# A change to a kernel

A Trainium2 kernel in Tile for eight cores. Each change is traced through the code before it is run; then its result is given, and at the end why.

## The inputs

From the reference program:

~~~python
D_MODEL = 1024
BATCH = 1
SEQ = 512
DEPTH = 1
CTX_LEN = 256
GRID_W = 64
N_ATTN_HEADS = 16
QK_NOPE_DIM = 64
QK_ROPE_DIM = 32
V_HEAD_DIM = 64
Q_LORA_RANK = 384
KV_LORA_RANK = 256
ROPE_THETA = 10000.0
Q_BLOCK = 128
ATTN_SCALE = (QK_NOPE_DIM + QK_ROPE_DIM) ** -0.5
N_SSD_HEADS = 16
SSD_HEAD_DIM = 64
SSD_GROUPS = 2
HEADS_PER_GROUP = N_SSD_HEADS // SSD_GROUPS
SSD_STATE = 128
SSD_CONV = 5
SSD_CHUNK = 128
D_INNER = N_SSD_HEADS * SSD_HEAD_DIM
GN = SSD_GROUPS * SSD_STATE
XBC_WIDTH = D_INNER + 2 * GN
ATTN_WIDTH = N_ATTN_HEADS * V_HEAD_DIM
MIX_WIDTH = ATTN_WIDTH + D_INNER
D_FF = 2816
FFN_CONV = 3
N_MOD = 6
EPS = 1e-6
IN_SPLITS = (Q_LORA_RANK, KV_LORA_RANK, QK_ROPE_DIM, D_INNER, XBC_WIDTH, 2 * N_SSD_HEADS)
IN_WIDTH = sum(IN_SPLITS)
IN_OFFSETS = tuple(int(o) for o in np.cumsum(IN_SPLITS)[:-1])
kernel_name = "hybrid_mla_ssd_diffusion_layer"
~~~

The reference program's inputs, by name, type and shape, before any split over the cores:

~~~text
x: bfloat16 [1, 512, 1024]
c: bfloat16 [1, 1024]
ctx: bfloat16 [1, 256, 1024]
c_ctx: bfloat16 [1024]
w_mod: bfloat16 [1, 1024, 6144]
b_mod: bfloat16 [1, 6144]
mix_pre_norm: bfloat16 [1, 1024]
mix_post_norm: bfloat16 [1, 1024]
w_in: bfloat16 [1, 1024, 3264]
q_norm: bfloat16 [1, 384]
w_q_up: bfloat16 [1, 384, 1536]
kv_norm: bfloat16 [1, 256]
w_kv_up: bfloat16 [1, 256, 2048]
ssd_conv_w: bfloat16 [1, 5, 1536]
ssd_conv_b: bfloat16 [1, 1536]
ssd_a_log: bfloat16 [1, 2, 16]
ssd_dt_bias: bfloat16 [1, 2, 16]
ssd_d: bfloat16 [1, 16]
ssd_norm: bfloat16 [1, 1024]
w_out: bfloat16 [1, 2048, 1024]
ffn_pre_norm: bfloat16 [1, 1024]
ffn_post_norm: bfloat16 [1, 1024]
w_up: bfloat16 [1, 1024, 5632]
ffn_conv_w: bfloat16 [1, 3, 2816]
ffn_conv_b: bfloat16 [1, 2816]
w_down: bfloat16 [1, 2816, 1024]
~~~

## The kernel

This version passes the check below. Parts that the changes do not touch are left out, as marked.

~~~python
from contextlib import ExitStack
import ml_dtypes
import numpy as np
import concourse.bass as bass
from concourse import mybir
BF = mybir.dt.bfloat16
F32 = mybir.dt.float32
AF = mybir.ActivationFunctionType
ALU = mybir.AluOpType
AXX = mybir.AxisListType.X
GROUPS = [list(range(8))]
AX = ("core_a", "core_b", "hbm")
EPS = 1e-6
ATTN_SCALE = 96 ** -0.5
SET_LNEXP = "natural_log_exp_and_others"
SET_SILU = "silu_and_others"
SET_GELU = "gelu_and_others"
def input_shard_spec():
    return {
        "c": (None, AX),
        "c_ctx": (AX,),
        "w_mod": (None, AX, None),
    }
PERM = {"woS", "woA", "wu", "xr", "cst", "ones", "eps", "one1", "st", "va", "vb", "junk", "m25", "gcol", "s1", "Gb0", "Gb1", "dgF",
        "pair", "gpad", "fcw", "fcb", "snv", "ssdG", "ssdW", "atG"}
SHARE = {"PT0": "g0", "PT1": "g1", "xt0": "g0", "xt1": "g1", "sqk": "sq", "sqq": "sq"}
C_I, C_TRF, C_TRB, C_SLF, C_SLB, C_MNF, C_MNB, C_NI, C_PAIR, C_NTF, C_NTB = [128 * i for i in range(11)]
C_N = 128 * 11
def _const_pack():
    i = np.arange(128)
    r, c = i[:, None], i[None, :]
    m = np.zeros((128, C_N), np.float32)
    m[:, C_I:C_I + 128] = r == c
# ... lines 34 to 44 left out
def _rope_pack():
    t = np.arange(512)
    row, col = (t // 64).astype(np.float32), (t % 64).astype(np.float32)
    inv = (10000.0 ** (-np.arange(0, 16, 2, dtype=np.float32) / 16)).astype(np.float32)
    ar, ac = row[:, None] * inv, col[:, None] * inv
    ang = np.concatenate([ar, ar, ac, ac], -1).T
    m = np.zeros((128, 1024), np.float32)
    m[0:64, 0:512] = 1.0
    m[64:96, 0:512] = np.cos(ang)
    m[96:128, 0:512] = np.sin(ang)
    m[64:96, 512:1024] = np.sin(ang)
    return m.astype(ml_dtypes.bfloat16)
def _sel_pack():
    m = np.zeros((8, 32, 4), np.float32)
    for r in range(8):
        for d in range(2):
            for g in range(2):
                m[r, d * 16 + g * 8 + r, d * 2 + g] = 1.0
    return m
def kernel(tc, ins, outs):
    nc = tc.nc
    out = outs[0]
    V, S, P, T, SP = nc.vector, nc.scalar, nc.gpsimd, nc.tensor, nc.sync
    es = ExitStack()
    with es:
# ... lines 70 to 74 left out
        def tl(name, shape, dt=BF):
            if name in SHARE:
                return cur[0].tile(shape, dt, name=name, tag=SHARE[name])
            return (sb if name in PERM else cur[0]).tile(shape, dt, name=name)
        def pt1(name, dt=F32):
            return ps1.tile([128, 512] if dt == F32 else [128, 1024], dt, name=name, tag="p1")
        def pt2(name, dt=F32):
            return ps2.tile([128, 1024] if dt == F32 else [128, 2048], dt, name=name, tag="p2")
        es.enter_context(tc.manual_schedule(engines={mybir.EngineType.Activation, mybir.EngineType.DVE, mybir.EngineType.PE, mybir.EngineType.Pool, mybir.EngineType.SP}))
        S.preload_act_table_set(SET_LNEXP)
        SZ = [128, 128, 96]
        wm0 = tl("wm0", [128, 2048])
        hM = tl("hM", [128, 8, 512])
        hC = tl("hC", [128, 8, 256])
        wA = tl("wA", [128, 8, 128])
        wB = tl("wB", [128, 8, 128])
        wX = tl("wX", [128, 8, 128])
        wZ = tl("wZ", [128, 8, 128])
        preBC = tl("preBC", [128, 776])
        preX = tl("preX", [128, 776])
        dgX = tl("dgX", [128, 5, 128])
        dgB = tl("dgB", [128, 5, 32])
        ckvS = tl("ckvS", [32, 768])
        cqS = tl("cqS", [48, 512])
        sB = tl("sB", [128, 768])
        sC = tl("sC", [128, 512])
        krt = tl("krt", [128, 2, 512])
        dtS = tl("dtS", [128, 768], F32)
        m01g = tl("m01g", [128, 8, 32], F32)
        m01s = tl("m01s", [128, 32], F32)
        wm1 = tl("wm1", [128, 4096])
        xts = [tl(f"xt{i}", [128, 3, 1024]) for i in range(2)]
        def xt(t):
            return xts[t // 3][:, t % 3, :]
        cT = tl("cT", [128, 2])
        cst = tl("cst", [128, C_N])
        va_rows = tl("va_rows", [56, 128])
        vb_rows = tl("vb_rows", [37, 128])
        ctab = nc.inline_tensor(_const_pack(), name="ctab")
        SP.dma_start(out=cT[:, 0:1], in_=ins["c"].rearrange("o k -> k o"))
        SP.dma_start(out=cT[:, 1:2], in_=ins["c_ctx"].rearrange("(k o) -> k o", o=1))
        SP.dma_start(out=va_rows[0:48, :], in_=ins["b_mod"][0].rearrange("(a b) -> a b", b=128))
        SP.dma_start(out=va_rows[48:56, :], in_=ins["mix_pre_norm"][0].rearrange("(a b) -> a b", b=128))
        SP.dma_start(out=wm0[:], in_=ins["w_mod"][0, :, 0:2048])
        SP.dma_start(out=xt(0), in_=ins["x"][0, 0:128, :])
        SP.dma_start(out=cst[:, 0:128], in_=ctab[:, 0:128])
        SP.dma_start(out=xt(1), in_=ins["x"][0, 128:256, :])
        for t in (2, 3):
            SP.dma_start(out=xt(t), in_=ins["x"][0, 128 * t:128 * t + 128, :])
        for t in (4, 5):
            SP.dma_start(out=xt(t), in_=ins["ctx"][0, 128 * t - 512:128 * t - 384, :])
        pid = SP.partition_id()
        wi = ins["w_in"][0].rearrange("(k p) c -> p k c", p=128)
        SP.dma_start(out=wA[:, :, 64:96], in_=wi[:, :, 640:672])
        SP.dma_start(out=wA[:, :, 0:32], in_=wi[:, :, bass.ds(pid * 32 + 384, 32)])
        SP.dma_start(out=wA[:, :, 32:64], in_=wi[:, :, bass.ds(pid * 32 + 2720, 32)])
        SP.dma_start(out=wA[:, :, 96:128], in_=wi[:, :, 3232:3264])
        SP.dma_start(out=wB[:, :, 0:48], in_=wi[:, :, bass.ds(pid * 48, 48)])
        SP.dma_start(out=wB[:, :, 96:128], in_=wi[:, :, bass.ds(pid * 32 + 2976, 32)])
        for g in range(2):
            SP.dma_start(out=wX[:, :, 64 * g:64 * g + 64], in_=wi[:, :, bass.ds(pid * 64 + 1696 + 512 * g, 64)])
        rope = tl("rope", [128, 1024])
        rtab = nc.inline_tensor(_rope_pack(), name="rtab")
        SP.dma_start(out=rope[:], in_=rtab[:, :])
        for g in range(2):
            SP.dma_start(out=wZ[:, :, 64 * g:64 * g + 64], in_=wi[:, :, bass.ds(pid * 64 + 672 + 512 * g, 64)])
        wkv_raw = tl("wkv_raw", [128, 2, 256])
        wkvv = ins["w_kv_up"][0].rearrange("(r j p) c -> r j p c", r=8, j=2)
        for j in range(2):
            SP.dma_start(out=wkv_raw[:, j, :], in_=wkvv[:, j, :, bass.ds(pid * 256, 256)])
        wq_raw = tl("wq_raw", [128, 3, 192])
        wqv = ins["w_q_up"][0].rearrange("(r j p) c -> r j p c", r=8, j=3)
        for j in range(3):
            SP.dma_start(out=wq_raw[:, j, :], in_=wqv[:, j, :, bass.ds(pid * 192, 192)])
        SP.dma_start(out=cst[:, 128:C_N], in_=ctab[:, 128:C_N])
        woS = tl("woS", [128, 8, 1024])
        woA = tl("woA", [128, 8, 1024])
        wu = tl("wu", [128, 8, 704])
        ident = cst[:, C_I:C_I + 128]
        ones = tl("ones", [128, 512])
        eps = tl("eps", [128, 1], F32)
        one1 = tl("one1", [128, 1], F32)
        gpad = tl("gpad", [128, 3, 514])
        vx = tl("vx", [128, 6, 2, 128])
        kT = [tl(f"kT{h}", [97, 768]) for h in range(2)]
        qT = [tl(f"qT{h}", [97, 512]) for h in range(2)]
        V.memset(ones[:], 1.0)
        V.memset(eps[:], EPS)
        V.memset(one1[:], 1.0)
        def warm(n, w=512):
            pdum = pt1("pdum")
            for i in range(n):
                T.matmul(pdum[:, 0:w], lhsT=ones[:, 0:128], rhs=ones[:, 0:w], start=True, stop=True)
        warm(11)
        junk = tl("junk", [128, 1024])
        junkV = tl("junkV", [128, 1024])
        st = tl("st", [128, 16], F32)
        rs = tl("rs", [128, 32], F32)
        ce = tl("ce", [128, 2], F32)
        cs = tl("cs", [128, 2])
        cw5 = tl("cw5", [6, 192])
        hvr = tl("hvr", [1, 12])
        sel = tl("sel", [128, 4], F32)
        ppid = P.partition_id()
        pA = pt2("pA")
        block1 = tc.collective(replica_groups=GROUPS, shared_outs=[m01g[:]], sems=1)
        cc = block1.__enter__()
        S.activation(out=ce[:], in_=cT[:], func=AF.Exp, scale=-1.0)
        V.tensor_scalar(out=ce[:], in0=ce[:], scalar1=1.0, scalar2=None, op0=ALU.add)
        V.reciprocal(ce[:], ce[:])
        V.tensor_tensor(cs[:], ce[:], cT[:], op=ALU.mult)
        pm = pt1("pm")
        for j in range(16):
            T.matmul(pm[:, 2 * j:2 * j + 2], lhsT=wm0[:, 128 * j:128 * j + 128], rhs=cs[:], start=True, stop=True)
        T.matmul(pm[:, 64:120], lhsT=va_rows[:], rhs=ident[0:56, 0:56], start=True, stop=True)
        va = tl("va", [128, 56], F32)
        vb = tl("vb", [128, 37], F32)
        bm, n_mixpre = va[:, 0:48], va[:, 48:56]
        n_ffnpre, n_mixpost, n_ffnpost, qnv, snv = (vb[:, a:a + n] for a, n in ((0, 8), (8, 8), (16, 8), (24, 5), (29, 8)))
        S.activation(out=junk[:], in_=xt(0), func=AF.Square, accum_out=rs[:, 0:1])
        V.tensor_copy(m01s[:], pm[:, 0:32])
        V.tensor_copy(va[:], pm[:, 64:120])
        inc = cc.remote_dma_broadcast_einops(m01g[:], m01s[:], remote_sem=cc.sems[0], repeat="R p f -> S p R f")
        cc.wait_inc(cc.sems[0], inc, acquire=[m01g[:]])
        scw, scb = ins["ssd_conv_w"][0], ins["ssd_conv_b"]
        for a, w, m, o in ((128, 32, 32, 1024), (160, 32, 32, 1280), (0, 64, 64, 0), (64, 64, 64, 512)):
            P.dma_start(out=cw5[0:5, a:a + w], in_=scw[:, bass.ds(ppid * m + o, w)])
            P.dma_start(out=cw5[5:6, a:a + w], in_=scb[0:1, bass.ds(ppid * m + o, w)])
        P.memset(wB[:, :, 48:64], 0.0)
        for t0 in (0, 16):
            P.tensor_scalar(out=wB[:, :, 64 + t0:72 + t0], in0=wA[:, :, 72 + t0:80 + t0], scalar1=-1.0, scalar2=None, op0=ALU.mult)
            P.tensor_copy(wB[:, :, 72 + t0:80 + t0], wA[:, :, 64 + t0:72 + t0])
        block1.__exit__(None, None, None)
        ckvG = tl("ckvG", [128, 2, 768])
        cqG = tl("cqG", [128, 3, 512])
        BG = tl("BG", [128, 2, 768])
        CG = tl("CG", [128, 2, 512])
# ... lines 212 to 215 left out
        P.dma_start(out=sel[96:128, :], in_=seltab[bass.ds(ppid, 1), :, :].rearrange("o a b -> (o a) b"))
        dtb = ins["ssd_dt_bias"][0].rearrange("d (g r) -> r d g", g=2)
        alg = ins["ssd_a_log"][0].rearrange("d (g r) -> r d g", g=2)
        dsk = ins["ssd_d"].rearrange("o (g r) -> r o g", g=2)
        with nc.allow_non_contiguous_dma(reason="small"):
            P.dma_start(out=hvr[:, 0:4].rearrange("p (o d g) -> p o d g", o=1, g=2), in_=dtb[bass.ds(ppid, 1), :, :].unsqueeze(0))
            P.dma_start(out=hvr[:, 4:8].rearrange("p (o d g) -> p o d g", o=1, g=2), in_=alg[bass.ds(ppid, 1), :, :].unsqueeze(0))
            P.dma_start(out=hvr[:, 8:10], in_=dsk[bass.ds(ppid, 1), 0, :])
        for n, k in enumerate(("ffn_pre_norm", "mix_post_norm", "ffn_post_norm")):
            P.dma_start(out=vb_rows[8 * n:8 * n + 8, :], in_=ins[k][0].rearrange("(a b) -> a b", b=128))
        P.dma_start(out=vb_rows[24:27, :].rearrange("j (r p) -> j r p", r=8), in_=ins["q_norm"][0].rearrange("(r j p) -> j r p", r=8, j=3))
        P.dma_start(out=vb_rows[27:29, :].rearrange("j (r p) -> j r p", r=8), in_=ins["kv_norm"][0].rearrange("(r j p) -> j r p", r=8, j=2))
        P.dma_start(out=vb_rows[29:37, :].rearrange("r (g p) -> r g p", g=2), in_=ins["ssd_norm"][0].rearrange("(g r p) -> r g p", g=2, r=8))
        for h in range(2):
            P.memset(kT[h][96:97, :], 1.0)
        P.memset(vx[:], 1.0)
        for t in (preBC, preX):
            for a, b in ((0, 2), (514, 518), (774, 776)):
                P.memset(t[:, a:b], 0.0)
        P.memset(gpad[:, :, 0:1], 0.0)
        P.memset(gpad[:, :, 513:514], 0.0)
        xb = [pt1(f"xb{i}", BF) for i in range(4)]
        xk = [xb[k // 2][:, 512 * (k % 2):512 * (k % 2) + 512] for k in range(8)]
        KO = [0, 2, 1, 3, 4, 6, 5, 7]
        pC = pt2("pC", BF)
        ck = [pC[:, 256 * k:256 * k + 256] for k in range(8)]
        def sq_split(t):
            a = 18 + 2 * t
            S.activation(out=junk[:, 0:512], in_=xt(t)[:, 0:512], func=AF.Square, accum_out=rs[:, a:a + 1])
            V.tensor_tensor_reduce(out=junkV[:, 0:512], in0=xt(t)[:, 512:1024], in1=xt(t)[:, 512:1024], scale=1.0, scalar=0.0,
                                   op0=ALU.mult, op1=ALU.add, accum_out=rs[:, a + 1:a + 2])
            V.tensor_tensor(rs[:, t:t + 1], rs[:, a:a + 1], rs[:, a + 1:a + 2], op=ALU.add)
        def rstd(t, n=1):
            S.activation(out=rs[:, 6 + t:6 + t + n], in_=rs[:, t:t + n], func=AF.Ln, scale=1.0 / 1024, bias=eps[:])
            S.activation(out=rs[:, 12 + t:12 + t + n], in_=rs[:, 6 + t:6 + t + n], func=AF.Exp, scale=-0.5)
            for e in range(t, t + n):
                V.tensor_scalar(out=xt(e), in0=xt(e), scalar1=rs[:, 12 + e:13 + e], scalar2=None, op0=ALU.mult)
        def xtr(e):
            for k in range(8):
                dst = xk[k][:, 128 * e:128 * e + 128] if e < 4 else ck[k][:, 128 * e - 512:128 * e - 384]
                T.transpose(dst, xt(e)[:, 128 * k:128 * k + 128], ident)
        def warm_A(n):
            for i in range(n):
                T.matmul(pA[:, 0:512], lhsT=ones[:, 0:128], rhs=ones[:], start=True, stop=True)
        warm_A(4)
        rstd(0)
        xtr(0)
        warm_A(4)
        sq_split(1)
        sq_split(2)
        rstd(1)
        xtr(1)
        warm_A(3)
        sq_split(3)
        rstd(2)
        xtr(2)
        warm_A(3)
        rstd(3)
        xtr(3)
        sq_split(4)
        sq_split(5)
        rstd(4, 2)
        warm_A(4)
        xtr(4)
        xtr(5)
        warm_A(4)
        m01 = tl("m01", [128, 16, 2], F32)
        sc = tl("sc", [128, 8, 2], F32)
        V.tensor_reduce(m01[:].rearrange("p a b -> p (a b)"), m01g[:].rearrange("p r j -> p j r"), axis=AXX, op=ALU.add)
        V.tensor_tensor(m01[:], m01[:], bm[:, 0:16].unsqueeze(2).to_broadcast([128, 16, 2]), op=ALU.add)
        V.scalar_tensor_tensor(out=sc[:], in0=m01[:, 8:16, :], scalar=1.0, in1=n_mixpre.unsqueeze(2).to_broadcast([128, 8, 2]),
                               op0=ALU.add, op1=ALU.mult)
        def modul(eng, o, i, k, e):
            if eng is S:
                S.activation(out=o, in_=i, func=AF.Identity, scale=sc[:, k, e:e + 1], bias=m01[:, k, e:e + 1])
            else:
                V.tensor_scalar(out=o, in0=i, scalar1=sc[:, k, e:e + 1], scalar2=m01[:, k, e:e + 1], op0=ALU.mult, op1=ALU.add)
        pB = None
        for n, k in enumerate(KO):
            modul((S, V)[n % 2], hM[:, k, :], xk[k], k, 0)
        for k in range(8):
            modul((S, V)[k // 4], hC[:, k, :], ck[k], k, 1)
        pB = pt1("pB")
        pcw = pt1("pcw")
        T.matmul(pcw[:, 0:6], lhsT=cw5[:, 0:128], rhs=ident[0:6, 0:6], start=True, stop=True)
        for q, a in ((32, 128), (64, 128), (96, 160)):
            T.matmul(pcw[q:q + 32, 8:14], lhsT=cw5[:, a:a + 32], rhs=ident[0:6, 0:6], start=True, stop=True)
        T.matmul(pcw[:, 16:26], lhsT=ones[0:1, 0:128], rhs=hvr[:, 0:10], start=True, stop=True)
        T.matmul(pcw[:, 32:69], lhsT=vb_rows[:], rhs=ident[0:37, 0:37], start=True, stop=True)
        for n, k in enumerate(KO):
            T.matmul(pA[:, 0:512], lhsT=wA[:, k, :], rhs=hM[:, k, :], start=(n == 0), stop=(n == 7))
            T.matmul(pB[:], lhsT=wB[:, k, :], rhs=hM[:, k, :], start=(n == 0), stop=(n == 7))
        cwX = tl("cwX", [128, 6], F32)
        cwB = tl("cwB", [128, 6], F32)
        hv = tl("hv", [128, 3, 4], F32)
        V.tensor_copy(cwX[:], pcw[:, 0:6])
        for q, n in ((32, 32), (64, 64)):
            V.tensor_copy(cwB[q:q + n, :], pcw[q:q + n, 8:14])
        V.tensor_copy(hv[:].rearrange("p a b -> p (a b)")[:, 0:10], pcw[:, 16:26])
        V.tensor_copy(vb[:], pcw[:, 32:69])
        for k in range(8):
            T.matmul(pA[:, 512:768], lhsT=wA[:, k, :], rhs=hC[:, k, :], start=(k == 0), stop=(k == 7))
        S.activation(out=preBC[96:128, 2:514], in_=pB[96:128, :], func=AF.Copy)
        S.activation(out=cqS[:], in_=pB[0:48, :], func=AF.Copy)
        V.tensor_copy(preBC[32:64, 2:514], pA[32:64, 0:512])
        for q in (32, 96):
            P.tensor_tensor(dgB[q:q + 32, :, :], ident[q:q + 32, q:q + 32].unsqueeze(1).to_broadcast([32, 5, 32]),
                            cwB[q:q + 32, 0:5].unsqueeze(2).to_broadcast([32, 5, 32]), op=ALU.mult)
        P.tensor_tensor(dgX[:], ident.unsqueeze(1).to_broadcast([128, 5, 128]), cwX[:, 0:5].unsqueeze(2).to_broadcast([128, 5, 128]), op=ALU.mult)
        pX = pt2("pX")
        for k in range(8):
            T.matmul(pX[:, 512:768], lhsT=wX[:, k, :], rhs=hC[:, k, :], start=(k == 0), stop=(k == 7))
        V.tensor_copy(preBC[32:64, 518:774], pA[32:64, 512:768])
        V.tensor_copy(ckvS[:], pA[0:32, 0:768])
        S.preload_act_table_set(SET_SILU)
        pcBC = pt1("pcBC")
        for k in range(5):
            T.matmul(pcBC[32:64, :], lhsT=dgB[32:64, k, :], rhs=preBC[32:64, k:k + 512], start=(k == 0), stop=(k == 4))
            T.matmul(pcBC[96:128, :], lhsT=dgB[96:128, k, :], rhs=preBC[96:128, k:k + 512], start=(k == 0), stop=(k == 4))
        for k in range(5):
            T.matmul(pcBC[64:96, 0:256], lhsT=dgB[32:64, k, :], rhs=preBC[32:64, 516 + k:772 + k], start=(k == 0), stop=(k == 4))
        for k in range(8):
            T.matmul(pX[:, 0:512], lhsT=wX[:, k, :], rhs=hM[:, k, :], start=(k == 0), stop=(k == 7))
        S.activation(out=sB[32:64, 0:512], in_=pcBC[32:64, :], func=AF.Silu, bias=cwB[32:64, 5:6])
        S.activation(out=sC[96:128, :], in_=pcBC[96:128, :], func=AF.Silu, bias=cwB[96:128, 5:6])
        S.activation(out=sB[32:64, 512:768], in_=pcBC[64:96, 0:256], func=AF.Silu, bias=cwB[64:96, 5:6])
        V.tensor_tensor(krt[64:96, 1, :], pB[64:96, :], rope[64:96, 512:1024], op=ALU.mult)
        V.tensor_copy(preX[:, 2:514], pX[:, 0:512])
        V.tensor_copy(preX[:, 518:774], pX[:, 512:768])
        V.tensor_tensor(krt[64:96, 0, :], pA[64:96, 0:512], rope[64:96, 0:512], op=ALU.mult)
        V.tensor_copy(kT[0][64:96, 512:768], pA[64:96, 512:768])
        pZ = pt1("pZ")
        for k in range(8):
            T.matmul(pZ[:], lhsT=wZ[:, k, :], rhs=hM[:, k, :], start=(k == 0), stop=(k == 7))
        TOK = [512, 640, 0, 128, 256, 384]
        pxc = pt2("pxc")
        for k in range(5):
            T.matmul(pxc[:, 0:512], lhsT=dgX[:, k, :], rhs=preX[:, k:k + 512], start=(k == 0), stop=(k == 4))
            T.matmul(pxc[:, 512:768], lhsT=dgX[:, k, :], rhs=preX[:, 516 + k:772 + k], start=(k == 0), stop=(k == 4))
        TOK = [512, 640, 0, 128, 256, 384]
        xsF = tl("xsF", [128, 768])
        sz = tl("sz", [128, 512])
        S.activation(out=sz[:], in_=pZ[:], func=AF.Silu)
        S.activation(out=xsF[:], in_=pxc[:, 0:768], func=AF.Silu, bias=cwX[:, 5:6])
        S.preload_act_table_set(SET_LNEXP)
        S.activation(out=dtS[96:128, :], in_=pA[96:128, 0:768], func=AF.Copy)
        xs = tl("xs", [128, 6, 128])
        u = tl("u", [128, 6, 4], F32)
        na = tl("na", [128, 6, 4], F32)
        dt = tl("dt", [128, 6, 4], F32)
        aB = tl("aB", [128, 6, 4])
        eA = tl("eA", [128, 4], F32)
        dec = tl("dec", [128, 36], F32)
        dtd = tl("dtd", [128, 2, 6, 2], F32)
        dtot = dec[:, 24:36].rearrange("p (c d) -> p c d", d=2)
        xd = [tl(f"xd{d}", [128, 4, 2, 64]) for d in range(2)]
        xdd = [tl(f"xdd{d}", [128, 6, 2, 64]) for d in range(2)]
        xsv = xs[:].rearrange("p c (g e) -> p c g e", g=2)
        dI = tl("dI", [128, 2, 128])
        for n, (dst, src, j) in enumerate(((cqG, cqS[:], 3), (ckvG, ckvS[:], 2), (BG, sB[32:64, :], 2), (CG, sC[96:128, :], 2))):
            inc = cc.remote_dma_broadcast_einops(dst[:], src, remote_sem=cc.sems[n], repeat="R (j p) f -> S (R p) j f", sizes={"j": j})
            cc.wait_inc(cc.sems[n], inc, acquire=[dst[:]])
        P.tensor_tensor(kT[0][64:96, 0:512], krt[64:96, 0, :], krt[64:96, 1, :], op=ALU.add)
        P.tensor_copy(kT[1][64:96, :], kT[0][64:96, :])
        for q in range(2):
            P.dma_start(out=wm1[:, 2048 * q:2048 * q + 2048], in_=ins["w_mod"][0, :, 2048 + 2048 * q:4096 + 2048 * q])
        for g in range(2):
            P.dma_start(out=woS[64 * g:64 * g + 64, :, :],
                        in_=ins["w_out"][0, 1024 + 512 * g:1536 + 512 * g, :].rearrange("(r p) c -> p r c", p=64))
        for h in range(2):
            P.dma_start(out=woA[:, 4 * h:4 * h + 4, :],
                        in_=ins["w_out"][0, 512 * h:512 * h + 512, :].rearrange("(r p) c -> p r c", p=128))
        xr = tl("xr", [128, 512])
        for h in range(2):
            P.dma_start(out=xr[64 * h:64 * h + 64, :], in_=ins["x"][0, bass.ds(ppid * 64, 64), 512 * h:512 * h + 512])
        wq = tl("wq", [128, 3, 2, 128])
        wqr = wq_raw[:].rearrange("p j (h c) -> p j h c", h=2)
        nqn = tl("nqn", [128, 5], F32)
        wkv = tl("wkv", [128, 2, 2, 128])
        for j in range(2):
            V.tensor_scalar(out=wkv[:, j, :, :].rearrange("p e (h c) -> p e h c", h=2),
                            in0=wkv_raw[:, j, :].rearrange("p (h e c) -> p e h c", h=2, e=2), scalar1=qnv[:, 3 + j:4 + j], scalar2=None, op0=ALU.mult)
        V.tensor_scalar(out=nqn[:], in0=qnv, scalar1=-1.0, scalar2=None, op0=ALU.mult)
        for j in range(3):
            V.tensor_scalar(out=wq[:, j, :, 0:96], in0=wqr[:, j, :, :], scalar1=qnv[:, j:j + 1], scalar2=None, op0=ALU.mult)
            rin = wqr[:, j, :, 64:96].rearrange("p h (t s e) -> p h t s e", t=2, s=2)
            rout = wq[:, j, :, 96:128].rearrange("p h (t s e) -> p h t s e", t=2, s=2)
            V.tensor_scalar(out=rout[:, :, :, 0, :], in0=rin[:, :, :, 1, :], scalar1=nqn[:, j:j + 1], scalar2=None, op0=ALU.mult)
            V.tensor_scalar(out=rout[:, :, :, 1, :], in0=rin[:, :, :, 0, :], scalar1=qnv[:, j:j + 1], scalar2=None, op0=ALU.mult)
        sqk = tl("sqk", [128, 2, 768])
        V.tensor_tensor(sqk[:], ckvG[:], ckvG[:], op=ALU.mult)
        sqq = tl("sqq", [128, 3, 512])
        V.tensor_tensor(sqq[:], cqG[:], cqG[:], op=ALU.mult)
        pk2 = pt2("pk2")
        for j in range(2):
            T.matmul(pk2[:, 0:512], lhsT=ones[:, 0:128], rhs=sqk[:, j, 0:512], start=(j == 0), stop=(j == 1))
            T.matmul(pk2[:, 512:768], lhsT=ones[:, 0:128], rhs=sqk[:, j, 512:768], start=(j == 0), stop=(j == 1))
        pxt = pt1("pxt", BF)
        for c in range(6):
            T.transpose(pxt[:, 128 * c:128 * c + 128], xsF[:, TOK[c]:TOK[c] + 128], ident)
        pq2 = pt1("pq2")
        for j in range(3):
            T.matmul(pq2[:], lhsT=ones[:, 0:128], rhs=sqq[:, j, :], start=(j == 0), stop=(j == 2))
        pd = pt1("pd")
        for c in range(6):
            T.matmul(pd[:, 4 * c:4 * c + 4], lhsT=dtS[96:128, TOK[c]:TOK[c] + 128], rhs=sel[96:128, :], start=True, stop=True)
        rk32 = tl("rk32", [128, 768], F32)
        rk = tl("rk", [128, 768])
        S.activation(out=rk32[:], in_=pk2[:, 0:768], func=AF.Ln, scale=1.0 / 256, bias=eps[:])
        S.activation(out=rk[:], in_=rk32[:], func=AF.Exp, scale=-0.5)
        V.tensor_tensor(u[:], pd[:, 0:24].rearrange("p (c q) -> p c q", q=4), hv[:, 0:1, :].to_broadcast([128, 6, 4]), op=ALU.add)
        V.scalar_tensor_tensor(out=na[:], in0=u[:], scalar=-1.0, in1=u[:], op0=ALU.mult, op1=ALU.min)
        S.activation(out=eA[:], in_=hv[:, 1, :], func=AF.Exp)
        S.activation(out=na[:], in_=na[:], func=AF.Exp)
        S.activation(out=na[:], in_=na[:], func=AF.Ln, bias=one1[:])
        V.tensor_copy(xs[:].rearrange("p c d -> p (c d)"), pxt[:, 0:768])
        V.scalar_tensor_tensor(out=dt[:], in0=u[:], scalar=0.0, in1=na[:], op0=ALU.max, op1=ALU.add)
        V.scalar_tensor_tensor(out=aB[:], in0=dt[:], scalar=-1.0, in1=eA[:].unsqueeze(1).to_broadcast([128, 6, 4]), op0=ALU.mult, op1=ALU.mult)
        rq32 = tl("rq32", [128, 512], F32)
        rq = tl("rq", [128, 512])
        S.activation(out=rq32[:], in_=pq2[:], func=AF.Ln, scale=1.0 / 384, bias=eps[:])
        S.activation(out=rq[:], in_=rq32[:], func=AF.Exp, scale=-0.5)
        ckn = tl("ckn", [128, 2, 768])
        V.tensor_tensor(ckn[:], ckvG[:], rk[:].unsqueeze(1).to_broadcast([128, 2, 768]), op=ALU.mult)
        qtab = tl("qtab", [128, 512])
        V.tensor_tensor(qtab[:], rq[:], rope[:, 0:512], op=ALU.mult)
        pdc = pt1("pdc")
        aF, aBk = aB[:, :, 0:2], aB[:, :, 2:4]
        T.matmul(pdc[:, 0:12], lhsT=cst[:, C_SLF:C_SLF + 128], rhs=aF, start=True, stop=True)
        T.matmul(pdc[:, 12:24], lhsT=cst[:, C_SLB:C_SLB + 128], rhs=aBk, start=True, stop=True)
        aV = aB[:].rearrange("p c (d g) -> p c d g", g=2)
        for g in range(2):
            T.matmul(pdc[64 * g:64 * g + 64, 24:36], lhsT=ones[:, 0:64], rhs=aV[:, :, :, g], start=True, stop=True)
        BTk = tl("BTk", [128, 6, 2, 128])
        pbt = pt2("pbt", BF)
        for c in range(6):
            for j in range(2):
                n = 2 * c + j
                T.transpose(pbt[:, 128 * n:128 * n + 128], BG[:, j, TOK[c]:TOK[c] + 128], ident)
        BTf = BTk[:].rearrange("p c j n -> p (c j n)")
        S.activation(out=BTf[:], in_=pbt[:, 0:1536], func=AF.Copy)
        S.activation(out=dec[:], in_=pdc[:, 0:36], func=AF.Exp)
        for d in range(2):
            V.tensor_tensor(dtd[:, d, :, :], dec[:, 12 * d:12 * d + 12].rearrange("p (c g) -> p c g", g=2), dt[:, :, 2 * d:2 * d + 2], op=ALU.mult)
        W = [[tl(f"W{d}{g}", [128, 512]) for g in range(2)] for d in range(2)]
        E = [tl(f"E{d}", [128, 512]) for d in range(2)]
        TR, NT, MN = (C_TRF, C_TRB), (C_NTF, C_NTB), (C_MNF, C_MNB)
        def seg_mm(d, g):
            tr, nt, mn = (cst[:, q[d]:q[d] + 128] for q in (TR, NT, MN))
            pw = pt1("pw")
            T.matmul(pw[:], lhsT=ident, rhs=mn.unsqueeze(1).to_broadcast([128, 4, 128]), start=True, stop=False)
            for c in range(4):
                q = 2 * d + g
                acol = aB[:, 2 + c, q:q + 1]
                o = pw[:, 128 * c:128 * c + 128]
                T.matmul(o, lhsT=acol.to_broadcast([128, 128]), rhs=tr, start=False, stop=False)
                T.matmul(o, lhsT=nt, rhs=acol.to_broadcast([128, 128]), start=False, stop=(c == 3))
            return pw
        def cum_mm(d):
            pe = pt1("pe")
            tr = cst[:, TR[d]:TR[d] + 128]
            for c in range(4):
                for g in range(2):
                    T.matmul(pe[64 * g:64 * g + 64, 128 * c:128 * c + 128], lhsT=aB[:, 2 + c, 2 * d + g:2 * d + g + 1].to_broadcast([128, 64]),
                             rhs=tr, start=True, stop=True)
            return pe
        def exp_to(dst, src):
            S.activation(out=dst[:], in_=src[:], func=AF.Exp)
        pk = pt2("pk")
        for j in range(2):
            T.matmul(pk[:, 0:512], lhsT=wkv[:, j, 0, :], rhs=ckn[:, j, 0:512], start=(j == 0), stop=(j == 1))
            T.matmul(pk[:, 512:768], lhsT=wkv[:, j, 0, :], rhs=ckn[:, j, 512:768], start=(j == 0), stop=(j == 1))
        S.activation(out=kT[0][0:64, :], in_=pk[0:64, 0:768], func=AF.Copy)
        qt2 = tl("qt2", [128, 2, 512])
        def queries(h):
            pq = pt1("pq")
            for j in range(3):
                T.matmul(pq[:], lhsT=wq[:, j, h, :], rhs=cqG[:, j, :], start=(j == 0), stop=(j == 2))
            V.tensor_tensor(qT[h][0:96, :], pq[0:96, :], qtab[0:96, :], op=ALU.mult)
            V.tensor_tensor(qt2[64:96, h, :], pq[96:128, :], qtab[96:128, :], op=ALU.mult)
            V.tensor_tensor(qT[h][64:96, :], qT[h][64:96, :], qt2[64:96, h, :], op=ALU.add)
        def mk_xdd(eng, d):
            eng.tensor_tensor(xdd[d][:], xsv, dtd[:, d, :, :].unsqueeze(3).to_broadcast([128, 6, 2, 64]), op=ALU.mult)
        for d in range(2):
            P.tensor_tensor(xd[d][:], xsv[:, 2:6], dt[:, 2:6, 2 * d:2 * d + 2].unsqueeze(3).to_broadcast([128, 4, 2, 64]), op=ALU.mult)
# ... lines 501 to 503 left out
        def score_max(h, qt):
            pss = pt2("pss")
            T.matmul(pss[:, 0:512], lhsT=qT[h][0:96, 128 * qt:128 * qt + 128], rhs=kT[h][0:96, 0:512], start=True, stop=True)
            T.matmul(pss[:, 512:768], lhsT=qT[h][0:96, 128 * qt:128 * qt + 128], rhs=kT[h][0:96, 512:768], start=True, stop=True)
            V.reduce_max(mx[:, h, qt:qt + 1], pss[:, 0:768], axis=AXX)
        def negm(h):
            pmr = pt1("pmr")
            for qt in range(4):
                T.matmul(pmr[96:97, 128 * qt:128 * qt + 128], lhsT=mx[:, h, qt:qt + 1], rhs=cst[:, C_NI:C_NI + 128], start=True, stop=True)
            S.activation(out=qT[h][96:97, :], in_=pmr[96:97, :], func=AF.Copy)
        queries(0)
        pv = pt2("pv")
        for c in range(6):
            for j in range(2):
# ... lines 518 to 520 left out
        def cbs(g):
            pcb = pt1("pcb")
            gs = slice(64 * g, 64 * g + 64)
            for c in range(4):
                for j in range(2):
                    T.matmul(pcb[:, 128 * c:128 * c + 128], lhsT=BG[gs, j, 128 * c:128 * c + 128], rhs=CG[gs, j, 128 * c:128 * c + 128],
                             start=(j == 0), stop=(j == 1))
            S.activation(out=cb[g][:], in_=pcb[:], func=AF.Copy)
        exp_to(E[0], cum_mm(0))
        S.activation(out=vx[:, :, 0, 0:64], in_=pvv[:, :, 0, :], func=AF.Copy)
        S.activation(out=vx[:, :, 1, 64:128], in_=pvv[:, :, 1, :], func=AF.Copy)
        score_max(0, 0)
        score_max(0, 1)
        S.activation(out=kT[1][0:64, :], in_=pk[64:128, 0:768], func=AF.Copy)
        exp_to(W[0][0], seg_mm(0, 0))
        cbs(0)
# ... lines 537 to 540 left out
        CE = [tl(f"CE{d}", [128, 2, 512]) for d in range(2)]
        def mk_ce(eng, d):
            eng.tensor_tensor(CE[d][:], CG[:], E[d][:].unsqueeze(1).to_broadcast([128, 2, 512]), op=ALU.mult)
        mk_ce(P, 0)
        for g in range(2):
            P.tensor_tensor(W[0][g][:], W[0][g][:], cb[g][:], op=ALU.mult)
        for g in range(2):
            P.tensor_scalar(out=dI[:, g, :], in0=ident, scalar1=hv[:, 2, g:g + 1], scalar2=None, op0=ALU.mult)
        queries(1)
        negm(0)
# ... lines 551 to 554 left out
        for j in range(32):
            T.matmul(pm2[:, j:j + 1], lhsT=wm1[:, 128 * j:128 * j + 128], rhs=cs[:, 0:1], start=True, stop=True)
        V.tensor_copy(m25s[:], pm2[:, 0:32])
        inc = cc.remote_dma_broadcast_einops(m25g[:], m25s[:], remote_sem=cc.sems[4], repeat="R p f -> S p R f")
        cc.wait_inc(cc.sems[4], inc, acquire=[m25g[:]])
        block2.__exit__(None, None, None)
        wuv = ins["w_up"][0].rearrange("(k p) c -> p k c", p=128)
        for h in range(2):
            P.dma_start(out=wu[:, :, 352 * h:352 * h + 352], in_=wuv[:, :, bass.ds(ppid * 352 + 2816 * h, 352)])
        fcw = tl("fcw", [128, 3, 3])
        fcb = tl("fcb", [128, 3])
        fw = ins["ffn_conv_w"][0].rearrange("k c -> c k")
        fb = ins["ffn_conv_b"][0].rearrange("(c o) -> c o", o=1)
        with nc.allow_non_contiguous_dma(reason="small"):
            for i in range(3):
                SP.dma_start(out=fcw[0:SZ[i], i, :], in_=fw[bass.ds(pid * 352 + 128 * i, SZ[i]), :])
                SP.dma_start(out=fcb[0:SZ[i], i:i + 1], in_=fb[bass.ds(pid * 352 + 128 * i, SZ[i]), :])
        PT = [tl(f"PT{h}", [128, 6, 512]) for h in range(2)]
        atS = tl("atS", [128, 512])
        rec = tl("rec", [128, 2, 512], F32)
        def prob1(h, c):
            pst = pt1("pst1")
            T.matmul(pst[:], lhsT=kT[h][:, 128 * c:128 * c + 128], rhs=qT[h][:], start=True, stop=True)
            S.activation(out=PT[h][:, c, :], in_=pst[:], func=AF.Exp, scale=ATTN_SCALE)
        def prob2(h, c2):
            pst = pt2("pst")
            for e in range(2):
                c = 2 * c2 + e
                T.matmul(pst[:, 512 * e:512 * e + 512], lhsT=kT[h][:, 128 * c:128 * c + 128], rhs=qT[h][:], start=True, stop=True)
            S.activation(out=PT[h][:, 2 * c2:2 * c2 + 2, :].rearrange("p a b -> p (a b)"), in_=pst[:], func=AF.Exp, scale=ATTN_SCALE)
        def pv_out(h, po):
            for c in range(6):
                T.matmul(po[:], lhsT=vx[:, c, h, :], rhs=PT[h][:, c, :], start=(c == 0), stop=(c == 5))
        def finish_head(h, po):
            num = slice(64 * h, 64 * h + 64)
            den = slice(64 - 64 * h, 128 - 64 * h)
            S.activation(out=rec[num, 0, :], in_=po[den, :], func=AF.Ln)
            S.activation(out=rec[num, 1, :], in_=rec[num, 0, :], func=AF.Exp, scale=-1.0)
            V.tensor_tensor(atS[num, :], po[num, :], rec[num, 1, :], op=ALU.mult)
        score_max(1, 0)
# ... lines 595 to 605 left out
        H = [tl(f"H{d}", [128, 4, 128], F32) for d in range(2)]
        Hb = [tl(f"Hb{d}", [128, 4, 2, 64]) for d in range(2)]
        h0 = [tl(f"h0{d}", [128, 128], F32) for d in range(2)]
        CL = ([0, 1, 2, 3, 4], [1, 0, 5, 4, 3])
        pS5 = pt1("pS5")
        pS = []
        for d in range(2):
            pSd = pt1("pSd")
            pS.append([pSd[:, 128 * n:128 * n + 128] for n in range(4)] + [pS5[:, 128 * d:128 * d + 128]])
            for n, c in enumerate(CL[d]):
                for j in range(2):
                    for g in range(2):
                        T.matmul(pS[d][n][64 * g:64 * g + 64, 64 * j:64 * j + 64],
                                 lhsT=BTk[:, c, j, 64 * g:64 * g + 64], rhs=xdd[d][:, c, g, :], start=True, stop=True)
        def chain(d):
            V.tensor_copy(h0[d][:], pS[d][0])
            prev = h0[d][:]
            for n in range(1, 5):
                nxt = H[d][:, (n - 1 if d == 0 else 4 - n), :]
                V.scalar_tensor_tensor(out=nxt, in0=prev, scalar=dtot[:, CL[d][n], d:d + 1], in1=pS[d][n], op0=ALU.mult, op1=ALU.add)
                prev = nxt
            P.tensor_copy(Hb[d][:].rearrange("p c j e -> p (c j e)"), H[d][:].rearrange("p c e -> p (c e)"))
# ... lines 628 to 637 left out
        py = pt1("py")
# ... lines 639 to 668 left out
        V.scalar_tensor_tensor(out=s1[:], in0=m25[:, 16:24], scalar=1.0, in1=n_ffnpre, op0=ALU.add, op1=ALU.mult)
# ... lines 670 to 701 left out
        S.activation(out=st[:, 3:4], in_=pssd[:, 0:1], func=AF.Ln, scale=1.0 / 1024, bias=eps[:])
        S.activation(out=st[:, 4:5], in_=st[:, 3:4], func=AF.Exp, scale=-0.5)
# ... lines 704 to 708 left out
        V.tensor_scalar(out=mS[:], in0=pmS[:], scalar1=st[:, 4:5], scalar2=None, op0=ALU.mult)
# ... lines 710 to 715 left out
        def rms_col(src, c0):
            S.activation(out=junk[:, 0:512], in_=src, func=AF.Square, accum_out=st[:, c0:c0 + 1])
            pp = pt1("pp")
            T.matmul(pp[:, 0:1], lhsT=pair[:], rhs=st[:, c0:c0 + 1], start=True, stop=True)
            S.activation(out=st[:, c0 + 1:c0 + 2], in_=pp[:, 0:1], func=AF.Ln, scale=1.0 / 1024, bias=eps[:])
            S.activation(out=st[:, c0 + 2:c0 + 3], in_=st[:, c0 + 1:c0 + 2], func=AF.Exp, scale=-0.5)
            return st[:, c0 + 2:c0 + 3]
# ... lines 723 to 726 left out
        V.scalar_tensor_tensor(out=x2[:], in0=mxg[:], scalar=r1, in1=xr[:], op0=ALU.mult, op1=ALU.add)
        r2 = rms_col(x2[:], 8)
        x2n = tl("x2n", [128, 512])
        V.tensor_scalar(out=x2n[:], in0=x2[:], scalar1=r2, scalar2=None, op0=ALU.mult)
# ... lines 731 to 736 left out
        def colb(ap):
            return ap.rearrange("p (h j) -> p j h", h=2).unsqueeze(3).to_broadcast([128, 4, 2, 64])
# ... lines 739 to 746 left out
        def up(pt, i, val):
            n = SZ[i]
            o = 352 * val + 128 * i
            for k in range(8):
                T.matmul(pt[0:n, :], lhsT=wu[:, k, o:o + n], rhs=h2v[:, :, k % 4, k // 4, :], start=(k == 0), stop=(k == 7))
# ... lines 752 to 783 left out
        V.scalar_tensor_tensor(out=yb[:], in0=yo[:], scalar=r3, in1=x2[:], op0=ALU.mult, op1=ALU.add)
# ... lines 785 to 788 left out
        for h, eng in ((0, SP), (1, S)):
            eng.dma_start(out=out[0].rearrange("(r t) c -> t r c", t=64)[:, :, 512 * h:512 * h + 512], in_=oG[64 * h:64 * h + 64, :, :])
~~~

## The check

Each version is built for the chip and then run in the instruction-level simulator with its race detector on. The run must end, and the outputs must be finite and agree with the reference within bounds. A version can fail by a data race, a semaphore race, a deadlock, NaN or inf, wrong values, a read of memory that it has not written, or a refusal by the build. The simulator fills memory that was never written with NaN and refuses most reads of bytes that still belong to an earlier tile. Tile gives a tile its slot at its first write; tiles of one tag take their slots in the order in which the code first writes them, while other ready work may be reordered; a deadlock over slots is found when the kernel is built.

## Change 1, to the kernel above

~~~diff
--- before.py
+++ after.py
@@ -115,8 +115,8 @@
         SP.dma_start(out=cT[:, 1:2], in_=ins["c_ctx"].rearrange("(k o) -> k o", o=1))
         SP.dma_start(out=va_rows[0:48, :], in_=ins["b_mod"][0].rearrange("(a b) -> a b", b=128))
         SP.dma_start(out=va_rows[48:56, :], in_=ins["mix_pre_norm"][0].rearrange("(a b) -> a b", b=128))
+        SP.dma_start(out=xt(0), in_=ins["x"][0, 0:128, :])
         SP.dma_start(out=wm0[:], in_=ins["w_mod"][0, :, 0:2048])
-        SP.dma_start(out=xt(0), in_=ins["x"][0, 0:128, :])
         SP.dma_start(out=cst[:, 0:128], in_=ctab[:, 0:128])
         SP.dma_start(out=xt(1), in_=ins["x"][0, 128:256, :])
         for t in (2, 3):
@@ -176,7 +176,7 @@
         hvr = tl("hvr", [1, 12])
         sel = tl("sel", [128, 4], F32)
         ppid = P.partition_id()
-        pA = pt2("pA")
+        pW = pt2("pW")
         block1 = tc.collective(replica_groups=GROUPS, shared_outs=[m01g[:]], sems=1)
         cc = block1.__enter__()
         S.activation(out=ce[:], in_=cT[:], func=AF.Exp, scale=-1.0)
@@ -239,72 +239,78 @@
         KO = [0, 2, 1, 3, 4, 6, 5, 7]
         pC = pt2("pC", BF)
         ck = [pC[:, 256 * k:256 * k + 256] for k in range(8)]
-        def sq_split(t):
-            a = 18 + 2 * t
-            S.activation(out=junk[:, 0:512], in_=xt(t)[:, 0:512], func=AF.Square, accum_out=rs[:, a:a + 1])
-            V.tensor_tensor_reduce(out=junkV[:, 0:512], in0=xt(t)[:, 512:1024], in1=xt(t)[:, 512:1024], scale=1.0, scalar=0.0,
-                                   op0=ALU.mult, op1=ALU.add, accum_out=rs[:, a + 1:a + 2])
-            V.tensor_tensor(rs[:, t:t + 1], rs[:, a:a + 1], rs[:, a + 1:a + 2], op=ALU.add)
+        def sq(eng, t):
+            if eng is S:
+                S.activation(out=junk[:], in_=xt(t), func=AF.Square, accum_out=rs[:, t:t + 1])
+            else:
+                V.tensor_tensor_reduce(out=junkV[:], in0=xt(t), in1=xt(t), scale=1.0, scalar=0.0, op0=ALU.mult, op1=ALU.add,
+                                       accum_out=rs[:, t:t + 1])
         def rstd(t, n=1):
             S.activation(out=rs[:, 6 + t:6 + t + n], in_=rs[:, t:t + n], func=AF.Ln, scale=1.0 / 1024, bias=eps[:])
             S.activation(out=rs[:, 12 + t:12 + t + n], in_=rs[:, 6 + t:6 + t + n], func=AF.Exp, scale=-0.5)
-            for e in range(t, t + n):
-                V.tensor_scalar(out=xt(e), in0=xt(e), scalar1=rs[:, 12 + e:13 + e], scalar2=None, op0=ALU.mult)
+        def xn(e):
+            V.tensor_scalar(out=xt(e), in0=xt(e), scalar1=rs[:, 12 + e:13 + e], scalar2=None, op0=ALU.mult)
         def xtr(e):
             for k in range(8):
                 dst = xk[k][:, 128 * e:128 * e + 128] if e < 4 else ck[k][:, 128 * e - 512:128 * e - 384]
                 T.transpose(dst, xt(e)[:, 128 * k:128 * k + 128], ident)
         def warm_A(n):
             for i in range(n):
-                T.matmul(pA[:, 0:512], lhsT=ones[:, 0:128], rhs=ones[:], start=True, stop=True)
+                T.matmul(pW[:, 0:512], lhsT=ones[:, 0:128], rhs=ones[:], start=True, stop=True)
         warm_A(4)
         rstd(0)
+        xn(0)
         xtr(0)
-        warm_A(4)
-        sq_split(1)
-        sq_split(2)
-        rstd(1)
+        warm_A(8)
+        sq(V, 1)
+        sq(S, 2)
+        rstd(1, 2)
+        sq(V, 3)
+        sq(S, 4)
+        xn(1)
+        xn(2)
         xtr(1)
-        warm_A(3)
-        sq_split(3)
-        rstd(2)
         xtr(2)
-        warm_A(3)
+        warm_A(5)
         rstd(3)
+        xn(3)
         xtr(3)
-        sq_split(4)
-        sq_split(5)
-        rstd(4, 2)
-        warm_A(4)
-        xtr(4)
-        xtr(5)
-        warm_A(4)
         m01 = tl("m01", [128, 16, 2], F32)
         sc = tl("sc", [128, 8, 2], F32)
         V.tensor_reduce(m01[:].rearrange("p a b -> p (a b)"), m01g[:].rearrange("p r j -> p j r"), axis=AXX, op=ALU.add)
         V.tensor_tensor(m01[:], m01[:], bm[:, 0:16].unsqueeze(2).to_broadcast([128, 16, 2]), op=ALU.add)
         V.scalar_tensor_tensor(out=sc[:], in0=m01[:, 8:16, :], scalar=1.0, in1=n_mixpre.unsqueeze(2).to_broadcast([128, 8, 2]),
                                op0=ALU.add, op1=ALU.mult)
+        sq(S, 5)
+        rstd(4, 2)
+        warm_A(3)
         def modul(eng, o, i, k, e):
             if eng is S:
                 S.activation(out=o, in_=i, func=AF.Identity, scale=sc[:, k, e:e + 1], bias=m01[:, k, e:e + 1])
             else:
                 V.tensor_scalar(out=o, in0=i, scalar1=sc[:, k, e:e + 1], scalar2=m01[:, k, e:e + 1], op0=ALU.mult, op1=ALU.add)
-        pB = None
+        ME = (V, S, V, S, V, S, V, S)
         for n, k in enumerate(KO):
-            modul((S, V)[n % 2], hM[:, k, :], xk[k], k, 0)
-        for k in range(8):
-            modul((S, V)[k // 4], hC[:, k, :], ck[k], k, 1)
+            modul(ME[n], hM[:, k, :], xk[k], k, 0)
+            if n == 3:
+                xn(4)
+                xn(5)
         pB = pt1("pB")
+        pAx = pt1("pAx")
+        pAc = pt1("pAc")
         pcw = pt1("pcw")
         T.matmul(pcw[:, 0:6], lhsT=cw5[:, 0:128], rhs=ident[0:6, 0:6], start=True, stop=True)
         for q, a in ((32, 128), (64, 128), (96, 160)):
             T.matmul(pcw[q:q + 32, 8:14], lhsT=cw5[:, a:a + 32], rhs=ident[0:6, 0:6], start=True, stop=True)
         T.matmul(pcw[:, 16:26], lhsT=ones[0:1, 0:128], rhs=hvr[:, 0:10], start=True, stop=True)
-        T.matmul(pcw[:, 32:69], lhsT=vb_rows[:], rhs=ident[0:37, 0:37], start=True, stop=True)
         for n, k in enumerate(KO):
-            T.matmul(pA[:, 0:512], lhsT=wA[:, k, :], rhs=hM[:, k, :], start=(n == 0), stop=(n == 7))
+            T.matmul(pAx[:], lhsT=wA[:, k, :], rhs=hM[:, k, :], start=(n == 0), stop=(n == 7))
             T.matmul(pB[:], lhsT=wB[:, k, :], rhs=hM[:, k, :], start=(n == 0), stop=(n == 7))
+            if n == 4:
+                xtr(4)
+                xtr(5)
+        for k in range(8):
+            modul((S, V)[k >= 3], hC[:, k, :], ck[k], k, 1)
         cwX = tl("cwX", [128, 6], F32)
         cwB = tl("cwB", [128, 6], F32)
         hv = tl("hv", [128, 3, 4], F32)
@@ -312,12 +318,11 @@
         for q, n in ((32, 32), (64, 64)):
             V.tensor_copy(cwB[q:q + n, :], pcw[q:q + n, 8:14])
         V.tensor_copy(hv[:].rearrange("p a b -> p (a b)")[:, 0:10], pcw[:, 16:26])
-        V.tensor_copy(vb[:], pcw[:, 32:69])
         for k in range(8):
-            T.matmul(pA[:, 512:768], lhsT=wA[:, k, :], rhs=hC[:, k, :], start=(k == 0), stop=(k == 7))
+            T.matmul(pAc[:, 0:256], lhsT=wA[:, k, :], rhs=hC[:, k, :], start=(k == 0), stop=(k == 7))
         S.activation(out=preBC[96:128, 2:514], in_=pB[96:128, :], func=AF.Copy)
         S.activation(out=cqS[:], in_=pB[0:48, :], func=AF.Copy)
-        V.tensor_copy(preBC[32:64, 2:514], pA[32:64, 0:512])
+        V.tensor_copy(preBC[32:64, 2:514], pAx[32:64, :])
         for q in (32, 96):
             P.tensor_tensor(dgB[q:q + 32, :, :], ident[q:q + 32, q:q + 32].unsqueeze(1).to_broadcast([32, 5, 32]),
                             cwB[q:q + 32, 0:5].unsqueeze(2).to_broadcast([32, 5, 32]), op=ALU.mult)
@@ -325,8 +330,11 @@
         pX = pt2("pX")
         for k in range(8):
             T.matmul(pX[:, 512:768], lhsT=wX[:, k, :], rhs=hC[:, k, :], start=(k == 0), stop=(k == 7))
-        V.tensor_copy(preBC[32:64, 518:774], pA[32:64, 512:768])
-        V.tensor_copy(ckvS[:], pA[0:32, 0:768])
+        V.tensor_copy(preBC[32:64, 518:774], pAc[32:64, 0:256])
+        V.tensor_copy(ckvS[:, 0:512], pAx[0:32, :])
+        V.tensor_copy(ckvS[:, 512:768], pAc[0:32, 0:256])
+        S.activation(out=dtS[96:128, 0:512], in_=pAx[96:128, :], func=AF.Copy)
+        S.activation(out=dtS[96:128, 512:768], in_=pAc[96:128, 0:256], func=AF.Copy)
         S.preload_act_table_set(SET_SILU)
         pcBC = pt1("pcBC")
         for k in range(5):
@@ -342,12 +350,15 @@
         V.tensor_tensor(krt[64:96, 1, :], pB[64:96, :], rope[64:96, 512:1024], op=ALU.mult)
         V.tensor_copy(preX[:, 2:514], pX[:, 0:512])
         V.tensor_copy(preX[:, 518:774], pX[:, 512:768])
-        V.tensor_tensor(krt[64:96, 0, :], pA[64:96, 0:512], rope[64:96, 0:512], op=ALU.mult)
-        V.tensor_copy(kT[0][64:96, 512:768], pA[64:96, 512:768])
+        V.tensor_tensor(krt[64:96, 0, :], pAx[64:96, :], rope[64:96, 0:512], op=ALU.mult)
+        V.tensor_copy(kT[0][64:96, 512:768], pAc[64:96, 0:256])
         pZ = pt1("pZ")
         for k in range(8):
             T.matmul(pZ[:], lhsT=wZ[:, k, :], rhs=hM[:, k, :], start=(k == 0), stop=(k == 7))
         TOK = [512, 640, 0, 128, 256, 384]
+        pvb = pt1("pvb")
+        T.matmul(pvb[:, 0:37], lhsT=vb_rows[:], rhs=ident[0:37, 0:37], start=True, stop=True)
+        V.tensor_copy(vb[:], pvb[:, 0:37])
         pxc = pt2("pxc")
         for k in range(5):
             T.matmul(pxc[:, 0:512], lhsT=dgX[:, k, :], rhs=preX[:, k:k + 512], start=(k == 0), stop=(k == 4))
@@ -358,7 +369,6 @@
         S.activation(out=sz[:], in_=pZ[:], func=AF.Silu)
         S.activation(out=xsF[:], in_=pxc[:, 0:768], func=AF.Silu, bias=cwX[:, 5:6])
         S.preload_act_table_set(SET_LNEXP)
-        S.activation(out=dtS[96:128, :], in_=pA[96:128, 0:768], func=AF.Copy)
         xs = tl("xs", [128, 6, 128])
         u = tl("u", [128, 6, 4], F32)
         na = tl("na", [128, 6, 4], F32)
~~~

### Trace

1. Hunks in order.
 - Hunk 1: the `xt(0)` load moves ahead of the `wm0` load on the SP queue.
 - Hunk 2: `pA` is replaced by `pW`, same `p2` tag and shape.
 - Hunk 3a: `sq_split` becomes `sq(eng, t)`, writing `rs[:, t]` from one engine. `xn` is split out of `rstd`. The order of sq, rstd, xn and xtr changes.
 - Hunk 3b: the `m01`/`sc` computation moves before `sq(S, 5)`. `ME` starts the moduls with V. `xn(4)` and `xn(5)` sit after modul n=3, and `xtr(4)` and `xtr(5)` after matmul trip n=4. The hC moduls come after the loop, S for k<3 and V for k>=3.
 - Hunk 3c: `pAx` and `pAc` (tag `p1`, one bank each) replace the two halves of `pA`. The vb matmul leaves `pcw`.
 - Hunks 4 to 8: readers of `pA` move to `pAx`/`pAc`. `ckvS` and `dtS` are written in two pieces, `dtS` earlier. `pvb` (`p1`) takes the vb transpose, and `vb` is copied after `pZ`.

2. SP order: does `xt(0)` before `wm0` matter? Each has its own destination, and the consumers wait on Tile's dependencies. `xts[0]` has tag "g0", and its later sharer `PT0` is written only in the attention part, after every `xt` read. Closed.

3. Who writes each `rs` column before it is read? Column 0 comes from the old Square in block1, read by `rstd(0)`. `sq(V, 1)` and `sq(S, 2)` write 1 and 2, then `rstd(1, 2)` reads 1:3, writes 7:9, then 13:15. `xn(1)` reads 13, `xn(2)` reads 14. `sq(V, 3)` writes 3 before `rstd(3)`, which fills 9 and 15. `sq(S, 4)` and `sq(S, 5)` write 4 and 5 before `rstd(4, 2)`, which fills 10:12 and 16:18. `xn(4)` and `xn(5)` read 16 and 17. The highest column touched is 17 of 32. Every column has its writer.

4. Is any `xt(e)` squared after being normalized, or transposed raw? `sq` precedes `xn` for 1, 2, 3, 4 and 5. For 1, 2 and 3, `xn` precedes `xtr`. For 4 and 5, `xn` is at modul trip 3 and `xtr` in the matmul loop. The values match the old order. `junk` and `junkV` are both [128, 1024], which holds the full-width product. The V form has both inputs on the same SBUF tile and start partition, so the different-quadrant hazard does not arise. Square, Ln, Exp and Identity run while the same `SET_LNEXP` load is active as before.

5. Does `m01` or `sc` now read something not ready? `n_mixpre` and `bm` are slices of `va`, copied inside block1, and `m01g` is acquired there. V merely waits for it sooner. Unaffected by vb.

6. PSUM slots for `p1`; the pool lines are left out. Four `xb` tiles live together need at least four slots, and two 2-bank `p2` slots beside them make 4 + 4 = 8 banks, the trn2 total. Take 4 and 2. First writes run: pdum, pm, xb0 to xb3, pcw, pAx, pB, pAc, pcBC, pZ, pvb. `pcw`, `pAx` and `pB` need three freed `xb` tiles, while PE stands in front of `xtr(4)`. Could a modul that frees an `xb` depend on a later PE instruction? Run it: KO = 0,2,1,3,4,6,5,7, so xb0 ends at n=2, xb1 at n=3, xb2 at n=6, xb3 at n=7. V does trips 0 and 2, then after trip 3 `xn(4)`, `xn(5)`, then trips 4 and 6; S does 1, 3, 5, 7. Their inputs are `xb` written by `xtr(0..3)`, `sc`/`m01` and `rs`, all independent of the loop's PE work. PE may stall at `pB` until trip 6, then goes on. No cycle.

7. Next, `xtr(4)` at trip n=4: it needs `xn(4)`, queued on V before trip 4. Its target `pC` is the second `p2` tile, first written here, and `pW` needs only one of the two slots. The hC moduls follow in both program positions and queues, and `pAc` needs xb3, freed by trip 7. Progress holds.

8. Do the transposes upset the open groups? By the Trainium skill's PSUM page, a bf16 transpose clears the bits of its own bank as a first matmul does. `pC` occupies banks other than `pAx` and `pB`, and two live tiles never share one. The accumulations of `pAx` and `pB`, begun at n=0 and ended at n=7, stay intact. Giving `pAc` its own bank separates it too.

9. Bank conflicts between readers: `pC` holds 512 bytes per k, so k=0..3 are in bank 0. S reads 0, 1, 2 and V reads 3 in that bank. Even two reads collide on this chip, but Tile tracks same-bank accesses by two engines within a tensor and serializes them, so V's k=3 follows S. The same ordering covers S and V reading `pAx`: V copies `preBC`, V `ckvS`, S `dtS`, V `krt`. The chain runs in code order, so neither engine waits on itself.

10. Later `p1` tiles. After the loop pcw, pAx, pB and pAc are four live. `pcBC` takes pcw's slot once cwX, cwB and hv are copied, all earlier on V. Before `pZ`, every reader of pcBC (three Silu), pB (last `krt[..., 1, :]`), pAx (last `krt[..., 0, :]`) and pAc (last `kT[0]` copy) is already in code order. `pX` matmuls also precede `pZ`, so the preX copies ahead of those krt reads can run. `pvb` takes another freed slot. Nothing waits on later code.

11. `p2`: pW's last access is `warm_A(3)`, so `pX` can use its slot. `pxc` can use pC's, last read by the hC moduls. `pk2` later follows pX, last read by the preX copies. The old late `pA` read is gone.

12. Index coverage. `ckvS[:, 0:512]` and `[:, 512:768]` cover 768; `dtS` likewise, on rows 96:128. `preBC[32:64, 518:774]` takes 256 columns from `pAc[32:64, 0:256]`. `kT[0][64:96, 512:768]` takes the context columns. `pAx` is written in 512 columns, `pAc` in 256, and no read goes beyond. Shapes agree, and no GpSimd instruction received a PSUM operand. `AF.Copy` before the SILU preload is served, since the ScalarE page puts copy in every set.

13. Is `vb` read between its old and new writing? The first printed users are `qnv` in the `wkv` scaling and `nqn`, after the broadcasts and after the copy from `pvb`. `hv` still comes from `pcw[:, 16:26]`, and `pcw` columns 32:69 have no reader left. `vb_rows` is filled by the same DMAs, earlier on P and SP's side. Closed by `V.tensor_copy(vb[:], pvb[:, 0:37])`.

14. Collective side: no wait, semaphore or broadcast changed; `cqS`, `ckvS`, `sB` and `sC` are complete before theirs. Stale names: no printed line still uses `pA` or `sq_split`; lines 212 to 215 are left out and marked as untouched.

15. Weighing: no fault emerged. The riskiest new access is the first write of `pB` while PE still owes `xtr(4)`; it closes because `modul(ME[n], hM[:, k, :], xk[k], k, 0)` needs nothing from that loop. Forecast: the version passes.

Verdict before the run: it passes the check (chance of passing: 87 in 100).

### Result

The version passed the check.

## Why change 1 passed

A near version read memory that it had not written, or went out of bounds:

~~~text
concourse.bass_interp.WorkerFailure: Worker process crashed during simulation: 1 (exit code 1), 2 (exit code 1), 3 (exit code 1), 5 (exit code 1), 6 (exit code 1), 7 (exit code 1), 8 (exit code 1)
Worker 1 raised RuntimeError: Attempt to read data for psum tensor pC_285 (id: 8) accessed memory that's uninitialized
(The other workers' errors are in this exception's `raised`, and on stderr.)
~~~

From that version to this one:

~~~diff
--- before.py
+++ after.py
@@ -296,6 +296,4 @@
                 xn(4)
                 xn(5)
-        for k in range(8):
-            modul((S, V)[k >= 3], hC[:, k, :], ck[k], k, 1)
         pB = pt1("pB")
         pAx = pt1("pAx")
@@ -312,4 +310,6 @@
                 xtr(4)
                 xtr(5)
+        for k in range(8):
+            modul((S, V)[k >= 3], hC[:, k, :], ck[k], k, 1)
         cwX = tl("cwX", [128, 6], F32)
         cwB = tl("cwB", [128, 6], F32)
~~~

The place most easily broken is the context path through `pC`. The change moves `xtr(4)` and `xtr(5)` into the matmul loop at `if n == 4:`, and these transposes are the only writers of `ck[k]`, the slices of `pC`. The readers are `modul((S, V)[k >= 3], hC[:, k, :], ck[k], k, 1)`. In this version that loop stands after the matmul loop, so Tile, which draws dependencies from code order, makes each read wait for both transposes.

The near version had the same lines, but the hC loop stood before `pB = pt1("pB")`, ahead of the only writers. A read traced before any write gets no dependency on a later one, and the message says so: psum tensor `pC_285` "accessed memory that's uninitialized". That the first such read was ScalarE's, k = 0, is likely; the message names no instruction.

The deciding rule comes from the code and the language of Tile, confirmed by the message. The rest holds: `hM` moduls need only `xtr(0)` to `xtr(3)`, `sc` and `m01`, so PE's waits for freed `p1` slots end, and `vb` is copied from `pvb` before its first printed use.

On a chip. No chip run of this version is shown, and a pass in the simulator leaves that open.

The trace in hindsight. Step 7 decided it: "The hC moduls follow in both program positions and queues". That closes the risk the near run shows, though step 15 ranked the first write of `pB` as riskiest instead.

False in step 1: "Hunks 4 to 8"; the diff has 7 hunks. False in step 13: `vb_rows` filled "on P and SP's side"; its six transfers are all `P.dma_start`, and SP fills `va_rows`. Half false in step 10: the preX copies stand ahead of the `pAx` read, `krt[64:96, 0, :]`, only; the `pB` read, `krt[64:96, 1, :]`, stands before them, which harms nothing.

The counts in steps 6 and 9 recompute: xb0 to xb3 end at trips 2, 3, 6 and 7, and `pC` holds 512 bytes per k. Steps 6, 7, 10 and 11 assume four `p1` and two `p2` slots, whose pool lines are left out. The build settles the slot-cycle doubt, since a deadlock over slots is found there; the run settles the bank-sharing doubts for the simulator only.

To carry over. When a change moves the producer of a PSUM tile into a later loop, check that every reader of that tile stands after it in the code, since Tile orders a read only behind writes already traced.
